# Vector-engine order around the start of the b_B step: the last tile's first-group convolution taps and the eviction of the first b_B unit

A Trainium2 kernel in raw Bass, reviewed for correctness before it was run.

## The reference

~~~python
import jax, jax.numpy as jnp
from jax import lax
import numpy as np
D_MODEL = 1024
BATCH = 1
SEQ = 512
DEPTH = 1
DEC_BATCH = 8
DEC_SEQ = 1
PAST_LEN = 4096
PAGE_SIZE = 128
D_A = D_MODEL
D_B = D_MODEL
GROUP = 128
CONV_A_W = 31
CONV_B_W = 3
CONV_F_W = 3
D_FF = 2816
D_IN = 2 * D_A + 3 * D_B + 2 * D_MODEL
RMS_EPS = 1e-6
LN_EPS = 1e-5
kernel_name = "hybrid_conformer_shortconv_convffn_step"
def _rmsnorm(x, g):
    xf = x.astype(jnp.float32)
    r = lax.rsqrt(jnp.mean(xf * xf, axis=-1, keepdims=True) + RMS_EPS)
    return (xf * r).astype(x.dtype) * g
def _layernorm(x, g, b):
    xf = x.astype(jnp.float32)
    mu = jnp.mean(xf, axis=-1, keepdims=True)
    var = jnp.mean(jnp.square(xf - mu), axis=-1, keepdims=True)
    return ((xf - mu) * lax.rsqrt(var + LN_EPS)).astype(x.dtype) * g + b
def _causal_dwconv(u, buf, w):
    width = w.shape[0]
    full = jnp.concatenate([buf.astype(u.dtype), u], axis=1)
    out = lax.conv_general_dilated(
        full, w[:, None, :].astype(u.dtype), window_strides=(1,), padding="VALID",
        dimension_numbers=("NWC", "WIO", "NWC"), feature_group_count=u.shape[-1])
    new_buf = full[:, full.shape[1] - (width - 1):]
    return out, new_buf
def _layer(x, buf_a, buf_b, buf_f, g_mix, w_in, conv_a_w, conv_a_b, ln_a_g, ln_a_b, w_a_out,
           conv_b_w, w_b_out, w_o, g_ffn, w_up, conv_f_w, w_down):
    h = _rmsnorm(x, g_mix)
    z = jnp.einsum("btd,de->bte", h, w_in)
    splits = np.cumsum([D_A, D_A, D_B, D_B, D_B, D_MODEL]).tolist()
    a_val, a_gate, b_B, b_C, b_x, g_A, g_B = jnp.split(z, splits, axis=-1)
    u = a_val * jax.nn.sigmoid(a_gate)
    v, new_a = _causal_dwconv(u, buf_a, conv_a_w)
    v = _layernorm(v + conv_a_b, ln_a_g, ln_a_b)
    y_a = jnp.einsum("btc,cd->btd", jax.nn.silu(v), w_a_out)
    q, new_b = _causal_dwconv(b_C * b_x, buf_b, conv_b_w)
    y_b = jnp.einsum("btc,cd->btd", b_B * q, w_b_out)
    merged = jax.nn.sigmoid(g_A) * y_a + jax.nn.sigmoid(g_B) * y_b
    x = x + jnp.einsum("btd,de->bte", merged, w_o)
    h2 = _rmsnorm(x, g_ffn)
    f = jnp.einsum("btd,df->btf", h2, w_up)
    f_gate, f_up = jnp.split(f, [D_FF], axis=-1)
    f_conv, new_f = _causal_dwconv(f_gate, buf_f, conv_f_w)
    x = x + jnp.einsum("btf,fd->btd", jax.nn.silu(f_conv) * f_up, w_down)
    return x, new_a, new_b, new_f
def _trunk(x, bufs_a, bufs_b, bufs_f, g_mix, w_in, conv_a_w, conv_a_b, ln_a_g, ln_a_b, w_a_out,
           conv_b_w, w_b_out, w_o, g_ffn, w_up, conv_f_w, w_down, g_final):
    new_a, new_b, new_f = [], [], []
    for l in range(DEPTH):
        x, na, nb, nf = _layer(x, bufs_a[l], bufs_b[l], bufs_f[l], g_mix[l], w_in[l], conv_a_w[l],
                               conv_a_b[l], ln_a_g[l], ln_a_b[l], w_a_out[l], conv_b_w[l], w_b_out[l],
                               w_o[l], g_ffn[l], w_up[l], conv_f_w[l], w_down[l])
        new_a.append(na); new_b.append(nb); new_f.append(nf)
    y = _rmsnorm(x, g_final)
    return y, jnp.stack(new_a), jnp.stack(new_b), jnp.stack(new_f)
def setup_inputs(seed: int = 0) -> dict:
    key = jax.random.key(seed)
    ks = jax.random.split(key, 24)
    f32 = jnp.float32
    nrm = lambda k, shape, s: (jax.random.normal(k, shape, f32) * s)
    return {
        "x_prompt": nrm(ks[0], (BATCH, SEQ, D_MODEL), 1.0),
        "x_sample": nrm(ks[1], (DEC_BATCH, DEC_SEQ, D_MODEL), 1.0),
        "state_conv_a": nrm(ks[2], (DEPTH, DEC_BATCH, CONV_A_W - 1, D_A), 0.5),
        "state_conv_b": nrm(ks[3], (DEPTH, DEC_BATCH, CONV_B_W - 1, D_B), 0.5),
        "state_conv_ffn": nrm(ks[4], (DEPTH, DEC_BATCH, CONV_F_W - 1, D_FF), 1.0),
        "g_mix": 1.0 + nrm(ks[5], (DEPTH, D_MODEL), 0.02),
        "w_in": nrm(ks[6], (DEPTH, D_MODEL, D_IN), D_MODEL ** -0.5),
        "conv_a_w": nrm(ks[7], (DEPTH, CONV_A_W, D_A), CONV_A_W ** -0.5),
        "conv_a_b": nrm(ks[8], (DEPTH, D_A), 0.02),
        "ln_a_g": 1.0 + nrm(ks[9], (DEPTH, D_A), 0.02),
        "ln_a_b": nrm(ks[10], (DEPTH, D_A), 0.02),
        "w_a_out": nrm(ks[11], (DEPTH, D_A, D_MODEL), D_A ** -0.5),
        "conv_b_w": nrm(ks[12], (DEPTH, CONV_B_W, D_B), CONV_B_W ** -0.5),
        "w_b_out": nrm(ks[13], (DEPTH, D_B, D_MODEL), D_B ** -0.5),
        "w_o": nrm(ks[14], (DEPTH, D_MODEL, D_MODEL), D_MODEL ** -0.5),
        "g_ffn": 1.0 + nrm(ks[15], (DEPTH, D_MODEL), 0.02),
        "w_up": nrm(ks[16], (DEPTH, D_MODEL, 2 * D_FF), D_MODEL ** -0.5),
        "conv_f_w": nrm(ks[17], (DEPTH, CONV_F_W, D_FF), CONV_F_W ** -0.5),
        "w_down": nrm(ks[18], (DEPTH, D_FF, D_MODEL), D_FF ** -0.5),
        "g_final": 1.0 + nrm(ks[19], (D_MODEL,), 0.02),
    }
def reference(x_prompt, x_sample, state_conv_a, state_conv_b, state_conv_ffn, g_mix, w_in, conv_a_w,
              conv_a_b, ln_a_g, ln_a_b, w_a_out, conv_b_w, w_b_out, w_o, g_ffn, w_up, conv_f_w,
              w_down, g_final):
    dt = x_prompt.dtype
    zeros_a = jnp.zeros((DEPTH, BATCH, CONV_A_W - 1, D_A), dt)
    zeros_b = jnp.zeros((DEPTH, BATCH, CONV_B_W - 1, D_B), dt)
    zeros_f = jnp.zeros((DEPTH, BATCH, CONV_F_W - 1, D_FF), dt)
    y_prompt, pa, pb, pf = _trunk(x_prompt, zeros_a, zeros_b, zeros_f, g_mix, w_in, conv_a_w, conv_a_b,
                                  ln_a_g, ln_a_b, w_a_out, conv_b_w, w_b_out, w_o, g_ffn, w_up,
                                  conv_f_w, w_down, g_final)
    y_sample, sa, sb, sf = _trunk(x_sample, state_conv_a, state_conv_b, state_conv_ffn, g_mix, w_in,
                                  conv_a_w, conv_a_b, ln_a_g, ln_a_b, w_a_out, conv_b_w, w_b_out, w_o,
                                  g_ffn, w_up, conv_f_w, w_down, g_final)
    return (y_prompt, y_sample, pa, pb, pf, sa, sb, sf)
_drawn_inputs = setup_inputs
def setup_inputs(seed=0):
    import zlib
    import numpy as np
    out = dict(_drawn_inputs(seed))
    spreads = {}
    factors = {'conv_a_b': 4.754, 'ln_a_g': 7.707, 'ln_a_b': 8.0, 'g_ffn': 2.911, 'g_final': 2.836}
    for name, (base, spread) in spreads.items():
        noise = np.random.default_rng([zlib.crc32(name.encode()), seed]).standard_normal(out[name].shape)
        drawn = base * np.exp(spread * noise) if base else spread * noise
        out[name] = __import__('jax').numpy.asarray(drawn.astype(out[name].dtype))
    for name, factor in factors.items():
        out[name] = (out[name] * factor).astype(out[name].dtype)
    return out
~~~

## The kernel before

This version passed the check below.

Parts that the change does not touch are left out, as marked.

~~~python
from contextlib import ExitStack
import concourse.bass as bass
from concourse import mybir
P = 128
ALU = mybir.AluOpType
ACT = mybir.ActivationFunctionType
F32 = mybir.dt.float32
F32R = mybir.dt.float32r
X = mybir.AxisListType.X
RMS_EPS = 1e-6
LN_EPS = 1e-5
RING = 4
POOL_TAPS = 11
DVE_TAPS = (14, 2, 4)
START = 1
def build(nc, x_prompt, x_sample, state_a, state_b, state_f, g_mix, w_in, conv_a_w, conv_a_b, ln_a_g, ln_a_b,
          w_a_out, conv_b_w, w_b_out, w_o, g_ffn, w_up, conv_f_w, w_down, g_final,
          y_prompt, y_sample, a_prompt, b_prompt, f_prompt, a_sample, b_sample, f_sample):
    _, SEQ, D = x_prompt.shape
    B = x_sample.shape[0]
    WA, WB = conv_a_w.shape[1], conv_b_w.shape[1]
    FF = w_down.shape[1]
    KT = D // P
    FT = FF // P
    N = SEQ + B
    H = N // 2
    PADA, PADB = WA - 1, WB - 1
    TT = SEQ // P
    POOL_N, DVE_N = POOL_TAPS, sum(DVE_TAPS)
    TAP_CUTS = [sum(DVE_TAPS[:j]) for j in range(len(DVE_TAPS) + 1)]
    MIX_N = DVE_TAPS[0]
    assert POOL_N + DVE_N == WA
    assert KT == 8 and FT == 22 and WB == 3 and N % 4 == 0 and H <= 512
    C_WA, C_BA, C_LG, C_LB, C_GM, C_GF, C_WB = 0, WA, WA + 1, WA + 2, WA + 3, WA + 4, WA + 5
    C_SB = C_WB + WB
    NC = C_SB + B * PADB
    CF_W = B * PADB
    NCF = CF_W + WB
    G_MIX, G_B, G_BOUT, G_GATE, G_AOUT, G_O, G_UP = 0, 32, 40, 48, 64, 72, 80
    G_DOWN = G_UP + 2 * FT
    KSPLIT = (6, 6, 5, 5)
    KFIRST = (0, 6, 12, 17)
    S_Q, S_V, S_M, S_H, S_G = 0, 8, 16, 24, 32
    SQUARE_STEPS = {2 + j: (2 * j, 2 * j + 1) for j in range(KT // 2)}
    ROOT_STEP = KT - 1
    with ExitStack() as ctx:
        def sb(name, shape, dt=F32, stack=ctx):
            return stack.enter_context(nc.sbuf_tensor(name, shape, dt))
        def sem(name):
            return ctx.enter_context(nc.semaphore(name))
# ... lines 51 to 64 left out
        UW = PADA + N
# ... lines 66 to 68 left out
        FREE = KT * (3 * N + UW) - 2 * (FT - KT) * N
# ... lines 70 to 84 left out
        psum = ctx.enter_context(nc.psum_tensor("psum", [P, 8, 512], F32))
# ... lines 86 to 91 left out
        TOK = [(TT, B)] + [(t, P) for t in range(TT)]
# ... lines 93 to 111 left out
        SH = B * PADA // 2
# ... lines 113 to 147 left out
        def summed(i, k):
            return (POOL_N - 1) * i + k + POOL_N
        def halves(ap):
            return ap.rearrange("p (a b) -> p a b", a=2)
        def tile(t, i, lo=0, hi=None):
            hi = t.shape[2] if hi is None else hi
            return t[:, bass.ds(i, 1), lo:hi].rearrange("p o n -> p (o n)")
        def scal(t, i, c):
            return t[:, bass.ds(i, 1), c:c + 1].rearrange("p o c -> p (o c)")
        def acc(s):
            return psum[:, 2 * (s % 2):2 * (s % 2) + 2, 0:H]
        stat_banks = psum[:, 6:8, 0:H]
        def kview(w, rows=None):
            w = w[0] if rows is None else w[0, rows[0]:rows[1], :]
            return w.rearrange("(k p) n -> p k n", p=P)
        wi = kview(w_in)
        COL = {"a_val": 0, "a_gate": D, "b_B": 2 * D, "b_C": 3 * D, "b_x": 4 * D, "g_A": 5 * D, "g_B": 6 * D}
        block = ctx.enter_context(nc.Block())
        @block.sync
        def _(sp):
# ... lines 168 to 175 left out
            def load(g, s, src, k=KT):
                sp.wait_ge(lo_done, g - (RING - 1))
                sp.dma_start(raw[:, s, 0:k, :], src).then_inc(raw_in[s], 16)
            def pairs(first, names, w, it):
                for s in range(4):
                    c = names[s % 2] + (s // 2) * P + 2 * P * it
# ... lines 182 to 186 left out
            with sp.Fori(1, KT // 2) as it:
                pairs(G_MIX + 8 * it, (COL["a_val"], COL["a_gate"]), wi, it)
                pairs(G_MIX + 8 * it + 4, (COL["b_C"], COL["b_x"]), wi, it)
            def plain(first, w, col):
                with sp.Fori(0, KT // RING) as it:
                    for s in range(RING):
# ... lines 193 to 218 left out
        def _(pool):
# ... lines 220 to 230 left out
            for i in range(KT):
                part = gate_a[:, i, 0:SEQ]
                for k in range(1, POOL_N):
                    pool.wait_ge(prod_in, POOL_N * i + k + 1)
                    pool.wait_ge(pool_sum, summed(i, k - 1))
                    pool.tensor_tensor(part, part, prods[:, k - 1, :], ALU.add).then_inc(pool_sum, 1)
        @block.scalar
        def _(sc):
            for started in (tail_b_done, win_done, fg_tail, silu_done, y_squared):
                sc.sem_inc(started, START)
            def hi_split(g, s, k=KT, first=False):
                if first:
                    sc.wait_ge(raw_in[s], 16)
# ... lines 244 to 247 left out
            def evict(g, t, out, func):
                sc.wait_ge(mm_done, g + 1)
                sc.wait_ge(evicted, out_of(t - 1))
                sc.activation(halves(out), acc(g_slot[0]), func).then_inc(evicted, 1)
            g_slot = [0]
            def act_hi_split(out, src, sem_, value, scale=None):
                sc.wait_ge(sem_, value)
                if scale is None:
# ... lines 256 to 267 left out
            sc.wait_ge(cst_turned, 1)
            sc.activation(cst[:, :, :], psum[:, 6, 0:KT * NC].rearrange("p (t c) -> p t c", c=NC), ACT.Copy).then_inc(cst_done, 1)
            sc.activation(rms_inv[:, SEQ:N], psum[:, 6, KT * NC:KT * NC + B], ACT.Copy).then_inc(rms_copied, 1)
            sc.wait_ge(x_turned, TT + 1)
            sc.activation(xT[:, 0:KT // 2, SEQ - P:SEQ], psum[:, 2 * (TT % 3), :].rearrange("p (k n) -> p k n", k=4),
                          ACT.Copy).then_inc(xT_half, 1)
            sc.wait_ge(rms_spread, TT + 1)
            sc.activation(rms_inv[:, 0:SEQ], psum[:, 7, 0:SEQ], ACT.Copy).then_inc(rms_copied, 1)
            hi_split(0, 0, first=True)
            for k in range(KT):
# ... lines 278 to 283 left out
            sc.activation(rs, ms, ACT.Sigmoid).then_inc(table_set, 1)
            def products(i, first, last):
                for k in range(first, last):
                    if k == 0:
                        sc.wait_ge(u_done, START + i + 1)
                        out = tile(gate_a, i, 0, SEQ)
                    else:
                        sc.wait_ge(pool_sum, summed(i - 1, k))
                        out = prods[:, k - 1, :]
                    sc.activation(out, tile(u, i, k, k + SEQ), ACT.Copy, scale=scal(cst, i, C_WA + k)).then_inc(prod_in, 1)
            prod_cuts = {2: ((0, 0, 4),), 3: ((0, 4, 8),), 4: ((0, 8, POOL_N), (1, 0, 1)), 5: ((1, 1, 4),), 6: ((1, 4, 8),),
                         7: ((1, 8, POOL_N),)}
            with sc.Fori(0, KT // 2) as it:
                for s in range(8):
# ... lines 298 to 309 left out
                    if s in (5, 7):
                        sc.wait_ge(evicted, out_of(g))
                        sc.activation(tail_b[:, :, bass.ds(i, 1)].rearrange("p r o -> p (r o)"), cx[:, SEQ:SEQ + PADB + B],
                                      ACT.Copy).then_inc(tail_b_done, 1)
            sc.wait_ge(u_done, START + KT)
            sc.dma_start(st_row, state_a[0].rearrange("b k c -> (b k) c")[:, 0:P].rearrange("(h p) c -> p h c", h=2)).then_inc(state_in, 16)
            for c, n, first in ((0, PADA, SEQ), (PADA * KT, B, PADA + SEQ)):
                sc.activation(a_pack[:, c:c + n * KT].rearrange("p (r t) -> p t r", t=KT), u[:, :, first:first + n],
                              ACT.Copy).then_inc(a_packed, 1)
            def state_tile(i, last=False):
                sc.wait_ge(state_turned, i + 1)
                sc.wait_ge(win_conv, START + 3 * i)
                sc.activation(win[:, :, 0:PADA], psum[:, 4, 0:B * PADA].rearrange("p (b k) -> p b k", k=PADA),
                              ACT.Copy).then_inc(win_done, 1)
                sc.activation(win[:, :, PADA:WA].rearrange("p b k -> p (b k)"), tile(u, i, PADA + SEQ, UW),
                              ACT.Copy).then_inc(win_done, 1)
                if not last:
                    src = state_a[0].rearrange("b k c -> (b k) c")[:, bass.ds(P * i + P, P)]
                    sc.dma_start(st_row, src.rearrange("(h p) c -> p h c", h=2)).then_inc(state_in, 16)
            def b_step(i, s, last=False):
                sc.wait_ge(pool_sum, summed(KT - 1, POOL_N - 1))
                act_hi_split(tile(mid, 2 * i), t2, evicted, out_of(G_B + i))
# ... lines 332 to 358 left out
            def gate_step(it, s):
# ... lines 360 to 362 left out
                if s % 2 == 0:
                    evict(g, g, tile(gate_a, i), ACT.Sigmoid)
                else:
                    sc.wait_ge(yb_gated, START + i)
# ... lines 367 to 373 left out
            def swish(t):
                sc.wait_ge(v_norm, t + 1)
                sc.wait_ge(prod_done, START + t)
                sc.activation(t0, v[:, t, :], ACT.Sigmoid, scale=cst[:, t, C_LG:C_LG + 1],
                              bias=cst[:, t, C_LB:C_LB + 1]).then_inc(v_sig, 1)
                sc.activation(v[:, t, :], v[:, t, :], ACT.Identity, scale=cst[:, t, C_LG:C_LG + 1],
                              bias=cst[:, t, C_LB:C_LB + 1]).then_inc(v_affine, 1)
            for step in range(2 * KT):
                if step == 2:
                    sc.wait_ge(v_done, KT)
                    sc.wait_ge(win_done, START + 2 * KT)
                    sc.dma_start(frow[0:CF_W, :], state_f[0].rearrange("b k c -> (b k) c")).then_inc(frows_in, 16)
                    sc.dma_start(frow[CF_W:NCF, :], conv_f_w[0]).then_inc(frows_in, 16)
# ... lines 387 to 396 left out
                if step >= KT:
                    t = step - KT
                    act_hi_split(mid[:, 2 * t, :], t2, prod_done, START + t + 1)
                    if t + 1 < KT:
                        swish(t + 1)
                gate_step(step // RING, step % RING)
                if step == ROOT_STEP:
                    swish(0)
            with sc.Fori(0, KT // RING) as it:
                for s in range(RING):
                    i = RING * it + s
                    act_hi_split(tile(act, 2 * i), t2, prod_done, START + KT + i + 1)
                    hi_split(G_AOUT + RING + i, s)
            with sc.Fori(0, KT // RING) as it:
                for s in range(RING):
                    i = RING * it + s
                    sc.wait_ge(ssum_done, START + KT + i)
                    act_hi_split(tile(mid, 2 * i), tile(xT, i), evicted, out_of(G_O + i), scal(cst, i, C_GF))
                    sc.activation(t0, tile(xT, i), ACT.Square).then_inc(squared, 1)
                    hi_split(G_O + RING + i, s)
            sc.wait_ge(var_eps, 2)
            sc.activation(rinv, rinv, ACT.Sqrt).then_inc(var_root, 1)
            sc.activation(rs, ms, ACT.Silu).then_inc(table_set, 1)
            with sc.Fori(0, FT // 2) as it:
                for s in range(RING):
                    g = G_UP + RING * it + s
                    i = 2 * it + s // 2
                    hi_split(g + RING, s)
                    if s % 2 == 0:
                        sc.wait_ge(evicted, out_of(g))
                        sc.activation(tail_f[:, :, bass.ds(i, 1)].rearrange("p r o -> p (r o)"),
                                      cx[:, SEQ:SEQ + PADB + B], ACT.Copy).then_inc(fg_tail, 1)
                        sc.wait_ge(conv_f, START + 6 * i + 6)
                        sc.wait_ge(prod_done, START + 2 * KT + i)
                        sc.activation(t1, t0, ACT.Silu).then_inc(silu_done, 1)
                    else:
                        act_hi_split(tile(act, 2 * i), t2, prod_done, START + 2 * KT + i + 1)
            sc.wait_ge(mm_done, G_DOWN)
            sc.dma_start(gf_row[:, :], g_final.rearrange("(o d) -> o d", o=1).broadcast_to([P, D])).then_inc(gf_in, 16)
            nf, hb = PADB * FT, B // 2
            sc.wait_ge(act_lo, START + S_G + FT)
            for j in range(3):
                sc.wait_ge(f_turned, j + 1)
# ... lines 440 to 448 left out
            def y_square(n, par):
                for t in range(TT + 1):
                    rows = P if t < TT else B
                    src = psum[:, 4 + 2 * par, t * P:(t + 1) * P] if t < TT else psum[0:B, 5 + 2 * par, 0:P]
                    sc.activation(sq_junk[0:rows, t * P:(t + 1) * P], src, ACT.Square,
                                  accum_out=y_sq[0:rows, t, bass.ds(n, 1)]).then_inc(y_squared, 1)
            def down_split(n, s):
                hi_split(G_DOWN + RING * n + RING + s, s, KSPLIT[s])
            sc.wait_ge(y_sq_set, 1)
            for s in range(RING):
                down_split(0, s)
            with sc.Fori(0, KT // 2 - 1) as it:
                for par in range(2):
                    n = 2 * it + par
# ... lines 463 to 481 left out
        def _(ve):
            for started in (y_scaled, u_done, conv_b, win_conv, vsum_done, ssum_done, yb_gated, prod_done, conv_f, act_lo):
                ve.sem_inc(started, START)
            ve.sem_inc(evicted, out_of(-1))
            ve.memset(stat[:, :], 1.0).then_inc(stat_set, 1)
            def lo_split(g, s, k=KT, first=False):
                ve.wait_ge(hi_done, g + 1)
                if not first:
                    ve.wait_ge(mm_done, g - (RING - 1))
                ve.tensor_tensor(w_lo[:, s, 0:k, :], raw[:, s, 0:k, :], w_hi[:, s, 0:k, :], ALU.subtract).then_inc(lo_done, 1)
            def act_lo_split(out, src, hi, a):
                ve.wait_ge(act_hi, a + 1)
                ve.tensor_tensor(out, src, hi, ALU.subtract).then_inc(act_lo, 1)
            def out_of_psum(g, t):
                ve.wait_ge(mm_done, g + 1)
                ve.wait_ge(evicted, out_of(t - 1))
            def copy_xT(j):
                t, n = TOK[j]
                ve.wait_ge(x_turned, j + 1)
                pair = 2 * (j % 3)
                ve.tensor_scalar(xT[:, :, t * P:t * P + n].rearrange("p (b k) n -> p b k n", b=2),
                                 psum[:, pair:pair + 2, :].rearrange("p b (k n) -> p b k n", k=4)[:, :, :, 0:n],
                                 1.0, None, ALU.mult).then_inc(xT_done, 1)
            ve.memset(unit_row, 1.0).then_inc(unit_set, 1)
            ve.wait_ge(ident_set, 2)
            for j, (t, n) in enumerate(TOK):
                ve.wait_ge(x_squared, j + 1)
                ve.tensor_scalar(ms[0:n, t:t + 1], stat[0:n, 18 + t:19 + t], 1.0 / D, RMS_EPS, ALU.mult, ALU.add).then_inc(x_mean, 1)
                if 0 < j < TT:
                    copy_xT(j - 1)
                ve.wait_ge(x_root, j + 1)
                ve.reciprocal(rs[0:n, t:t + 1], rs[0:n, t:t + 1]).then_inc(x_inv, 1)
                ve.wait_ge(x_inv, j + 1)
                ve.tensor_scalar(diag[t][0:n, 0:n], ident[0:n, 0:n], rs[0:n, t:t + 1], None, ALU.mult).then_inc(diag_done, 1)
            copy_xT(TT - 1)
            ve.wait_ge(x_turned, TT + 1)
            ve.tensor_scalar(xT[:, KT // 2:KT, SEQ - P:SEQ], psum[:, 2 * (TT % 3) + 1, :].rearrange("p (k n) -> p k n", k=4),
                             1.0, None, ALU.mult).then_inc(xT_done, 1)
            ve.wait_ge(xT_done, TT + 1)
            ve.wait_ge(xT_half, 1)
# ... lines 522 to 524 left out
            for k in range(KT):
                if k >= 4:
                    ve.wait_ge((h_lo_even, h_lo_odd)[k % 2], k // 2 - 1)
                ve.scalar_tensor_tensor(out=h_tmp[k % 4], in0=xT[:, k, :], scalar=cst[:, k, C_GM:C_GM + 1], in1=rms_inv,
                                        op0=ALU.mult, op1=ALU.mult).then_inc(hg_done, 1)
                if k % 2 == 1:
                    ve.wait_ge(h_hi, k)
                    ve.tensor_tensor(act[:, 2 * k - 1, :], h_tmp[(k - 1) % 4], act[:, 2 * k - 2, :],
                                     ALU.subtract).then_inc(h_lo_even, 1)
            for s in range(RING):
                lo_split(s, s, first=True)
            def taps(i, first, last):
                for k in range(first, last):
                    group = max(j for j in range(len(DVE_TAPS)) if TAP_CUTS[j] <= k)
                    for lo, hi in ((0, SEQ // 2), (SEQ // 2, SEQ)):
                        src, w = tile(u, i, POOL_N + k + lo, POOL_N + k + hi), scal(cst, i, C_WA + POOL_N + k)
                        out = tile(v, i, lo, hi)
                        if k == 0:
                            ve.wait_ge(u_done, START + i + 1)
                            ve.tensor_scalar(out, src, w, scal(cst, i, C_BA), ALU.mult, ALU.add).then_inc(dve_tap, 1)
                            continue
                        if k > TAP_CUTS[group]:
                            ve.wait_ge(dve_tap, 2 * (KT * TAP_CUTS[group] + DVE_TAPS[group] * i + k - TAP_CUTS[group]) +
                                       (-1 if lo == 0 else 0))
                        ve.scalar_tensor_tensor(out=out, in0=src, scalar=w, in1=out, op0=ALU.mult,
                                                op1=ALU.add).then_inc(dve_tap, 1)
            def narrow(i, out_main, out_side, w, w_c, state, s_c, done):
                for k in range(WB):
                    wk = scal(w, i, w_c + k)
                    side = cx[:, PADB + SEQ:PADB + N] if k == PADB else \
                        state[:, bass.ds(i, 1), s_c + k:s_c + B * PADB:PADB].rearrange("p o b -> p (o b)")
                    for j, (out, src) in enumerate(((out_main, cx[:, k:k + SEQ]), (out_side, side))):
                        if k == 0:
                            ve.tensor_scalar(out, src, wk, None, ALU.mult).then_inc(done, 1)
                        else:
                            ve.wait_ge(done, START + 6 * i + 2 * k + j - 1)
                            ve.scalar_tensor_tensor(out=out, in0=src, scalar=wk, in1=out, op0=ALU.mult,
                                                    op1=ALU.add).then_inc(done, 1)
            cuts = {0: ((-1, 9, MIX_N),), 1: ((0, 0, 4),), 2: ((0, 4, 9),), 3: ((0, 9, 12),), 4: ((0, 12, MIX_N), (1, 0, 2)),
                    5: ((1, 2, 3),), 6: ((1, 3, 8),), 7: ((1, 8, 9),)}
            def mix_steps(it, first=False):
                for s in range(8):
                    g = G_MIX + 8 * it + s
                    i = 2 * it + (s % 4) // 2
                    if s in (1, 3):
                        ve.wait_ge(evicted, out_of(g))
                        ve.tensor_tensor(tile(u, i, PADA, UW), t0, t1, ALU.mult).then_inc(u_done, 1)
                    if s in (5, 7):
                        out_of_psum(g, g)
                        ve.wait_ge(tail_b_done, START + i)
                        ve.wait_ge(conv_b, START + 6 * i)
                        ve.tensor_tensor(halves(cx[:, PADB:PADB + N]), acc(s), halves(t0), ALU.mult).then_inc(evicted, 1)
                    lo_split(g + RING, s % RING)
                    if s in (5, 7):
                        ve.wait_ge(evicted, out_of(g))
                        narrow(i, tile(y_b, i, 0, SEQ), tile(y_b, i, SEQ, N), cst, C_WB, cst, C_SB, conv_b)
                    for tile_less, a, b in cuts[s]:
                        if not (first and tile_less < 0):
                            taps(2 * it + tile_less, a, b)
            mix_steps(0, first=True)
            with ve.Fori(1, KT // 2) as it:
                mix_steps(it)
            taps(KT - 1, cuts[0][0][1], MIX_N)
            ve.wait_ge(dve_tap, 2 * KT * TAP_CUTS[1])
            with ve.Fori(0, KT // RING) as it:
                for s in range(RING):
                    i = RING * it + s
                    out_of_psum(G_B + i, G_B + i)
                    ve.wait_ge(act_lo, START + i)
                    ve.wait_ge(conv_b, START + 6 * KT)
                    ve.tensor_tensor(halves(t2), acc(s), halves(tile(y_b, i)), ALU.mult).then_inc(evicted, 1)
                    taps(i, TAP_CUTS[1], TAP_CUTS[1] + 1)
                    act_lo_split(tile(mid, 2 * i + 1), t2, tile(mid, 2 * i), S_Q + i)
                    lo_split(G_B + RING + i, s)
                    ve.wait_ge(win_done, START + 2 * i + 2)
                    wa = cst[:, bass.ds(i, 1), C_WA:C_WA + WA].broadcast_to([P, B, WA])
                    ve.tensor_tensor(win_w, win, wa, ALU.mult).then_inc(win_conv, 1)
                    ve.wait_ge(win_conv, START + 3 * i + 1)
                    ve.tensor_reduce(win_sum, win_w, X, ALU.add).then_inc(win_conv, 1)
                    taps(i, TAP_CUTS[1] + 1, TAP_CUTS[2])
                    ve.wait_ge(win_conv, START + 3 * i + 2)
                    ve.tensor_scalar(tile(v, i, SEQ, N), win_sum, scal(cst, i, C_BA), None, ALU.add).then_inc(win_conv, 1)
            ve.wait_ge(tail_b_done, START + KT)
            ve.memset(vsum, 0.0).then_inc(sum_zero, 1)
            ve.wait_ge(sum_zero, 1)
            ve.wait_ge(dve_tap, 2 * KT * TAP_CUTS[2])
            ve.wait_ge(win_conv, START + 3 * KT)
            with ve.Fori(0, KT // RING) as it:
                for s in range(RING):
                    i = RING * it + s
                    taps(i, TAP_CUTS[2], DVE_N)
                    lo_split(G_BOUT + RING + i, s)
                    ve.wait_ge(pool_sum, summed(i, POOL_N - 1))
                    ve.wait_ge(dve_tap, 2 * (KT * TAP_CUTS[2] + DVE_TAPS[2] * (i + 1)))
                    ve.tensor_tensor(tile(v, i, 0, SEQ), tile(v, i, 0, SEQ), tile(gate_a, i, 0, SEQ), ALU.add).then_inc(v_done, 1)
                    ve.wait_ge(v_done, i + 1)
                    ve.wait_ge(vsum_done, START + i)
                    ve.tensor_tensor(vsum, vsum, tile(v, i), ALU.add).then_inc(vsum_done, 1)
            ve.memset(ones, 1.0 / D).then_inc(sum_zero, 1)
            ve.memset(ssum, 0.0).then_inc(sum_zero, 1)
            ve.wait_ge(sum_zero, 3)
            def gate_step(it, s):
                g = G_GATE + RING * it + s
                if s % 2 == 1:
                    i = 2 * it + s // 2
                    ve.wait_ge(evicted, out_of(g))
                    ve.tensor_tensor(tile(y_b, i), tile(y_b, i), t1, ALU.mult).then_inc(yb_gated, 1)
                lo_split(g + RING, s)
            def square_sum(t, at):
                ve.wait_ge(squared, at + t + 1)
                ve.wait_ge(ssum_done, START + at + t)
                ve.tensor_tensor(ssum, ssum, t0, ALU.add).then_inc(ssum_done, 1)
            def root(n, eps):
                ve.wait_ge(var_done, n)
                ve.tensor_scalar(halves(rinv), stat_banks, eps, None, ALU.add).then_inc(var_eps, 1)
                ve.wait_ge(var_root, n)
                ve.reciprocal(rinv, rinv).then_inc(rinv_done, 1)
                ve.wait_ge(rinv_done, n)
            for step in range(2 * KT):
                if step in SQUARE_STEPS:
                    if step == min(SQUARE_STEPS):
                        ve.wait_ge(mean_done, 1)
                    for t in SQUARE_STEPS[step]:
                        ve.tensor_tensor(halves(v[:, t, :]), halves(v[:, t, :]), stat_banks, ALU.subtract).then_inc(centred, 1)
                if step == ROOT_STEP:
                    ve.wait_ge(frow_turned, 1)
                    root(1, LN_EPS)
                    ve.memset(ssum, 0.0).then_inc(sum_zero, 1)
                    ve.tensor_tensor(v[:, 0, :], v[:, 0, :], rinv, ALU.mult).then_inc(v_norm, 1)
                if step >= KT:
                    t = step - KT
                    ve.wait_ge(v_affine, t + 1)
                    ve.wait_ge(act_lo, START + S_V + t)
                    ve.tensor_tensor(t2, v[:, t, :], t0, ALU.mult).then_inc(prod_done, 1)
                    if t + 1 < KT:
                        ve.tensor_tensor(v[:, t + 1, :], v[:, t + 1, :], rinv, ALU.mult).then_inc(v_norm, 1)
                    act_lo_split(mid[:, 2 * t + 1, :], t2, mid[:, 2 * t, :], S_V + t)
                if step in SQUARE_STEPS:
                    square_sum(SQUARE_STEPS[step][0], 0)
# ... lines 664 to 666 left out
            ve.wait_ge(yb_gated, START + KT)
            with ve.Fori(0, KT // RING) as it:
                for s in range(RING):
                    i = RING * it + s
                    g = G_AOUT + i
                    out_of_psum(g, g)
                    ve.wait_ge(prod_done, START + KT + i)
                    ve.tensor_tensor(halves(t1), acc(s), halves(tile(gate_a, i)), ALU.mult).then_inc(evicted, 1)
                    ve.wait_ge(evicted, out_of(g))
                    ve.wait_ge(act_lo, START + S_M + i)
                    ve.tensor_tensor(t2, t1, tile(y_b, i), ALU.add).then_inc(prod_done, 1)
                    act_lo_split(tile(act, 2 * i + 1), t2, tile(act, 2 * i), S_M + i)
                    lo_split(g + RING, s)
            ve.wait_ge(sum_zero, 4)
            with ve.Fori(0, KT // RING) as it:
                for s in range(RING):
                    i = RING * it + s
                    g = G_O + i
                    out_of_psum(g, g)
                    ve.tensor_tensor(halves(tile(xT, i)), acc(s), halves(tile(xT, i)), ALU.add).then_inc(evicted, 1)
                    ve.wait_ge(act_hi, S_H + i + 1)
                    ve.wait_ge(evicted, out_of(g))
                    ve.scalar_tensor_tensor(out=tile(mid, 2 * i + 1), in0=tile(xT, i), scalar=scal(cst, i, C_GF),
                                            in1=tile(mid, 2 * i), op0=ALU.mult, op1=ALU.subtract).then_inc(act_lo, 1)
                    square_sum(i, KT)
                    lo_split(g + RING, s)
            root(2, RMS_EPS)
            ve.memset(cx[:, 0:PADB], 0.0).then_inc(sum_zero, 1)
            ve.wait_ge(sum_zero, 5)
            ve.wait_ge(cst_f_done, 1)
            with ve.Fori(0, FT // 2) as it:
                for s in range(RING):
                    g = G_UP + RING * it + s
                    i = 2 * it + s // 2
                    out_of_psum(g, g)
                    if s % 2 == 0:
                        ve.wait_ge(fg_tail, START + i)
                        ve.wait_ge(conv_f, START + 6 * i)
                        ve.wait_ge(silu_done, START + i)
                        ve.tensor_tensor(halves(cx[:, PADB:PADB + N]), acc(s), halves(rinv), ALU.mult).then_inc(evicted, 1)
                        ve.wait_ge(evicted, out_of(g))
                        narrow(i, t0[:, 0:SEQ], t0[:, SEQ:N], cst_f, CF_W, cst_f, 0, conv_f)
                        lo_split(g + RING, s)
                    else:
                        ve.tensor_tensor(halves(up_n), acc(s), halves(rinv), ALU.mult).then_inc(evicted, 1)
                        ve.wait_ge(evicted, out_of(g))
                        ve.wait_ge(silu_done, START + i + 1)
                        ve.wait_ge(act_lo, START + S_G + i)
                        ve.tensor_tensor(t2, up_n, t1, ALU.mult).then_inc(prod_done, 1)
                        lo_split(g + RING, s)
                        act_lo_split(tile(act, 2 * i + 1), t2, tile(act, 2 * i), S_G + i)
            def down_split(n, s):
                lo_split(G_DOWN + RING * n + RING + s, s, KSPLIT[s])
            def down_out(n, par):
                ve.wait_ge(mm_done, G_DOWN + RING * n + RING)
                ve.wait_ge(evicted, out_of(G_DOWN + n - 1))
                ve.wait_ge(y_turned, START + n)
                ve.tensor_tensor(halves((t0, t1)[par]), acc(par), halves(tile(xT, n)), ALU.add).then_inc(evicted, 1)
            def y_scale(n, par):
                ve.wait_ge(y_turned, START + n + 1)
                at = bass.ds(P * n, P)
                ve.tensor_tensor(y[:, 0:TT, at], psum[:, 4 + 2 * par, :].rearrange("p (t c) -> p t c", c=P),
                                 gf_row[:, at].rearrange("p (o c) -> p o c", o=1).broadcast_to([P, TT, P]),
                                 ALU.mult).then_inc(y_scaled, 1)
                ve.tensor_tensor(y[0:B, TT, at], psum[0:B, 5 + 2 * par, 0:P], gf_row[0:B, at], ALU.mult).then_inc(y_scaled, 1)
            ve.memset(y_sq, 1.0).then_inc(y_sq_set, 1)
            for s in range(RING - 1):
# ... lines 734 to 736 left out
            ve.wait_ge(gf_in, 16)
            with ve.Fori(0, KT // 2 - 1) as it:
                for par in range(2):
                    n = 2 * it + par
# ... lines 741 to 749 left out
            ve.wait_ge(y_squared, START + (TT + 1) * KT)
            ve.tensor_reduce(stat[:, 18:18 + TT + 1], y_sq, X, ALU.add).then_inc(y_sum, 1)
            ve.wait_ge(y_sum, 1)
            ve.tensor_scalar(ms, stat[:, 18:18 + TT + 1], 1.0 / D, RMS_EPS, ALU.mult, ALU.add).then_inc(y_stat, 1)
            ve.wait_ge(y_root, 1)
            ve.reciprocal(rs, rs).then_inc(y_inv, 1)
            ve.wait_ge(y_inv, 1)
            ve.wait_ge(y_scaled, START + 2 * KT)
            for t, n in TOK[0:TT - 1]:
                ve.tensor_scalar(y[0:n, t, :], y[0:n, t, :], rs[0:n, t:t + 1], None, ALU.mult).then_inc(y_done, 1)
        @block.tensor
        def _(pe):
# ... lines 762 to 784 left out
            spread_rms(TT)
            def unit(g, s, rhs, t=None, dst=None, ks=range(KT), first=True, final=True, done=None,
                     midway=None):
                t = g if t is None else t
                dst = s if dst is None else dst
                if first:
                    pe.wait_ge(evicted, out_of(t - 2))
                pe.wait_ge(hi_done, g + 1)
                a = psum[:, 2 * (dst % 2):2 * (dst % 2) + 2, 0:H]
                for j, k in enumerate(ks):
                    if done is not None:
                        pe.wait_ge(*done(k))
                    for part in range(2):
                        for h in range(2):
                            pe.matmul(a[:, h, :], w_hi[:, s, j, :], rhs[:, 2 * k + part, h * H:(h + 1) * H],
                                      start=first and j == 0 and part == 0, stop=False)
                if midway is not None:
                    midway()
                lo_pass(g, s, rhs, a, ks, final)
            def lo_pass(g, s, rhs, a, ks=range(KT), final=True):
                pe.wait_ge(lo_done, g + 1)
                for j, k in enumerate(ks):
                    for h in range(2):
                        last = pe.matmul(a[:, h, :], w_lo[:, s, j, :], rhs[:, 2 * k, h * H:(h + 1) * H],
                                         start=False, stop=final and j == len(ks) - 1)
                last.then_inc(mm_done, 1)
            def first_units():
# ... lines 812 to 814 left out
                for k in range(KT):
                    pe.wait_ge((h_lo_even, h_lo_odd)[k % 2], k // 2 + 1)
                    for s in range(2):
                        if k == 0:
                            pe.wait_ge(hi_done, s + 1)
                        for part in range(2):
                            for h in range(2):
                                pe.matmul(a[s][:, h, :], w_hi[:, s, k, :], act[:, 2 * k + part, h * H:(h + 1) * H],
                                          start=k == 0 and part == 0, stop=False)
                for s in range(2):
                    lo_pass(s, s, act, a[s])
# ... lines 826 to 829 left out
            def tiles_from(a):
                return lambda k: (act_lo, START + a + 1 + k)
            first_units()
            for s in range(2, 8):
# ... lines 834 to 837 left out
            def b_unit(i, s):
                unit(G_B + i, s, act)
                pe.wait_ge(state_in, 16 * i + 16)
                pe.wait_ge(win_done, START + 2 * i)
                for h in range(2):
                    last = pe.transpose(psum[:, 4, h * SH:(h + 1) * SH], st_row[:, h, :], ident[0:SH, 0:SH])
# ... lines 844 to 857 left out
            for step in range(KT):
# ... lines 859 to 863 left out
                if step == min(SQUARE_STEPS) + 1:
                    pe.wait_ge(frows_in, 32)
                    pe.wait_ge(win_done, START + 2 * KT)
                    for k in range(FT):
                        last = pe.transpose(psum[:, 4, k * NCF:(k + 1) * NCF], frow[:, k * P:(k + 1) * P], ident[0:NCF, 0:NCF])
# ... lines 869 to 896 left out
            def turn(n, par):
                pe.wait_ge(evicted, out_of(G_DOWN + n))
                src = (t0, t1)[par]
                for t in range(TT):
                    pe.transpose(psum[:, 4 + 2 * par, t * P:(t + 1) * P], src[:, t * P:(t + 1) * P], ident[:, :])
                pe.transpose(psum[0:B, 5 + 2 * par, 0:P], src[:, SEQ:N], ident[:, :]).then_inc(y_turned, 1)
            def down(n, par, turned=None):
                for s in range(RING):
                    unit(G_DOWN + RING * n + s, s, act, t=G_DOWN + n, dst=par,
# ... lines 906 to 922 left out
_INS = ['x_prompt', 'x_sample', 'state_conv_a', 'state_conv_b', 'state_conv_ffn', 'g_mix', 'w_in', 'conv_a_w',
        'conv_a_b', 'ln_a_g', 'ln_a_b', 'w_a_out', 'conv_b_w', 'w_b_out', 'w_o', 'g_ffn', 'w_up', 'conv_f_w',
        'w_down', 'g_final']
def kernel(**inputs):
# ... lines 927 to 932 left out
    for name in _INS:
        a = np.ascontiguousarray(inputs[name])
        arrays[f"in_{name}"] = a
        args.append(nc.dram_tensor(f"in_{name}", a.shape, mb.dt.from_np(a.dtype), kind="ExternalInput").ap())
# ... lines 937 to 942 left out
    for i, shape in enumerate(outs):
        args.append(nc.dram_tensor(f"out_{i}", shape, mb.dt.float32, kind="ExternalOutput").ap())
# ... lines 945 to 948 left out
~~~

## The change

The vector engine used to finish the last five first-group taps of channel tile 7 before it evicted the first b_B matmul unit, so the tensor and scalar engines waited for that eviction. The body of the b_B loop becomes a helper, `b_step`, and its first call issues the taps after the eviction, so the scalar engine's split and later matmuls can run underneath them. The first four steps are unrolled with constant indices so that only step 0 carries the extra work, and the remaining four run in `ve.Fori(1, KT // RING)`.

~~~diff
--- before.py
+++ after.py
@@ -583,28 +583,32 @@
                             taps(2 * it + tile_less, a, b)
             mix_steps(0, first=True)
             with ve.Fori(1, KT // 2) as it:
                 mix_steps(it)
-            taps(KT - 1, cuts[0][0][1], MIX_N)
-            ve.wait_ge(dve_tap, 2 * KT * TAP_CUTS[1])
-            with ve.Fori(0, KT // RING) as it:
-                for s in range(RING):
-                    i = RING * it + s
-                    out_of_psum(G_B + i, G_B + i)
-                    ve.wait_ge(act_lo, START + i)
-                    ve.wait_ge(conv_b, START + 6 * KT)
-                    ve.tensor_tensor(halves(t2), acc(s), halves(tile(y_b, i)), ALU.mult).then_inc(evicted, 1)
-                    taps(i, TAP_CUTS[1], TAP_CUTS[1] + 1)
-                    act_lo_split(tile(mid, 2 * i + 1), t2, tile(mid, 2 * i), S_Q + i)
-                    lo_split(G_B + RING + i, s)
-                    ve.wait_ge(win_done, START + 2 * i + 2)
-                    wa = cst[:, bass.ds(i, 1), C_WA:C_WA + WA].broadcast_to([P, B, WA])
-                    ve.tensor_tensor(win_w, win, wa, ALU.mult).then_inc(win_conv, 1)
-                    ve.wait_ge(win_conv, START + 3 * i + 1)
-                    ve.tensor_reduce(win_sum, win_w, X, ALU.add).then_inc(win_conv, 1)
-                    taps(i, TAP_CUTS[1] + 1, TAP_CUTS[2])
-                    ve.wait_ge(win_conv, START + 3 * i + 2)
-                    ve.tensor_scalar(tile(v, i, SEQ, N), win_sum, scal(cst, i, C_BA), None, ALU.add).then_inc(win_conv, 1)
+            def b_step(i, s, first=False):
+                out_of_psum(G_B + i, G_B + i)
+                ve.wait_ge(act_lo, START + i)
+                ve.wait_ge(conv_b, START + 6 * KT)
+                ve.tensor_tensor(halves(t2), acc(s), halves(tile(y_b, i)), ALU.mult).then_inc(evicted, 1)
+                if first:
+                    taps(KT - 1, cuts[0][0][1], MIX_N)
+                    ve.wait_ge(dve_tap, 2 * KT * TAP_CUTS[1])
+                taps(i, TAP_CUTS[1], TAP_CUTS[1] + 1)
+                act_lo_split(tile(mid, 2 * i + 1), t2, tile(mid, 2 * i), S_Q + i)
+                lo_split(G_B + RING + i, s)
+                ve.wait_ge(win_done, START + 2 * i + 2)
+                wa = cst[:, bass.ds(i, 1), C_WA:C_WA + WA].broadcast_to([P, B, WA])
+                ve.tensor_tensor(win_w, win, wa, ALU.mult).then_inc(win_conv, 1)
+                ve.wait_ge(win_conv, START + 3 * i + 1)
+                ve.tensor_reduce(win_sum, win_w, X, ALU.add).then_inc(win_conv, 1)
+                taps(i, TAP_CUTS[1] + 1, TAP_CUTS[2])
+                ve.wait_ge(win_conv, START + 3 * i + 2)
+                ve.tensor_scalar(tile(v, i, SEQ, N), win_sum, scal(cst, i, C_BA), None, ALU.add).then_inc(win_conv, 1)
+            for s in range(RING):
+                b_step(s, s, first=s == 0)
+            with ve.Fori(1, KT // RING) as it:
+                for s in range(RING):
+                    b_step(RING * it + s, s)
             ve.wait_ge(tail_b_done, START + KT)
             ve.memset(vsum, 0.0).then_inc(sum_zero, 1)
             ve.wait_ge(sum_zero, 1)
             ve.wait_ge(dve_tap, 2 * KT * TAP_CUTS[2])
~~~

## The check

The check is the build for the chip, then a run in the instruction-level simulator with its race detector on. The run must end, and the outputs must be finite and agree with the reference within bounds. The ways it can end:

A. it passes
B. a data race: two accesses to the same memory (SBUF, PSUM or DRAM) that nothing orders, a PSUM bank conflict among them
C. a semaphore race: a wait that different increments can meet, or an increment or clear that is not ordered with a wait and can change what the wait sees
D. deadlock or hang: instructions wait on each other for ever, whether the build finds the cycle, the simulator stops, or the run times out
E. NaN or inf turns up in an output or on the way
F. wrong values: finite, but they differ from the reference by more than the check allows
G. a read of memory that was never written or still holds another tile's data, or an access out of bounds
H. the build refuses the kernel: no space, an operand or instruction that the hardware rules do not allow, or a check of the builder such as low-precision accumulation
I. the chip stops the program with an error

## The review, before the run

The arithmetic is unchanged. What moves is one eviction, which now precedes ten vector instructions (`taps(KT - 1, 9, 14)`, two halves each) and one wait. The questions are what that eviction needed from the taps, and what other engines inferred from it.

**Deadlock.** The first eviction waits for four things.
- `mm_done` must reach 33. Unit 32 needs `lo_done` and `hi_done` at 33. The last mix step has g = 31 and calls `lo_split(35)`, so the vector side is already issued. The visible scalar mix code does not depend on `dve_tap`.
- `evicted` must reach `out_of(31)`, which the vector engine itself posted in step s = 7.
- `act_lo` must reach START, its initial value.
- `conv_b` must reach START + 48. Eight `narrow` calls of six increments give that, all before this point.

None of these needs the moved taps. The taps wait only on `dve_tap`, which only the vector engine increments in the code shown. Next, `act_lo_split` waits for `act_hi`, which needs the scalar engine to see `out_of(G_B)` and the final `pool_sum`. Pool needs only products and `u`. `lo_split(36)` needs `mm_done` 33, already met. No cycle.

**Counts on `dve_tap`.** Program order of its increments is the same. Tiles 0–6 give 7·28 = 196, and tile 7 with k = 0..8 gives 18, so 214 stand before the moved taps. At k = 9 the low half waits for 2·(98+9)−1 = 213 and the high half for 214. Both are satisfiable, and each covers the same half's preceding tap. After k = 13 the count is 224, which equals `2 * KT * TAP_CUTS[1]`. That wait still stands ahead of `taps(i, TAP_CUTS[1], TAP_CUTS[1] + 1)`, whose first tap of a group has no wait of its own. The read of `v` tile 0 after group 0 is therefore ordered.

**Lost transitive ordering.** `evicted >= out_of(G_B)` no longer implies that the tile 7 group-0 taps are done. Those taps read `u` and `cst` and update `v`. All three stay live through groups 1 and 2 for every tile, so nobody may reuse that memory this early. The scalar engine's write of `mid` is guarded by `sc.wait_ge(pool_sum, summed(KT - 1, POOL_N - 1))`, independent of the taps.

**`t2`.** It is written earlier in time, but the removed predecessors gave no cross-engine ordering, because the taps synchronise only with `dve_tap` here. `t2` is live together with `t0`, `t1`, `cx` and `mid` elsewhere, so an overlap with those is excluded. Its later writes wait for `act_lo`, and the intervening taps do not touch it. Its read in `act_lo_split` follows `act_hi`.

**PSUM.** `acc(0)` is read after `mm_done`. The tensor engine reuses it only after `evicted >= out_of(t - 2)`. An earlier eviction only releases it sooner.

**Window path.** `win_w`, `win_sum` and the v side columns keep the chain START+3i+1, +2, +3. Each step still contributes three increments, 24 in all, matching the later `START + 3 * KT`.

**Trip coverage and build.** The static steps are i = 0..3. `Fori(1, 2)` is one trip, i = 4..7. Weight slot `s` and parity are unchanged. Constant indices through `bass.ds(i, 1)` were already used by `mix_steps(0, first=True)`, and the broadcast view of `cst` has the same shape. The moved taps use `cuts[0][0][1]` = 9 and run once, because `first=s == 0`.

**Numerics and initialisation.** Every `v` element receives the same taps in the same order, and no new read precedes its write.

The place that deserves the least trust is the early write of `t2`. The allocation lines are not shown, and an alias with the pool's `prods` would be exposed sooner. The old version had no vector wait on `pool_sum` there either and passed, and `mid` is the buffer the scalar engine protects.

Chances: A 93%, B 2%, C 1%, D 2%, E 0.3%, F 0.7%, G 0.3%, H 0.6%, I 0.1%.

Forecast: A.

## The result

The version passed the check.

## Why

The change moves one PSUM eviction ahead of ten vector instructions, their own `dve_tap` waits, and one more wait. It holds because that eviction needs nothing from the moved taps. No line shown takes the eviction as a sign that those taps have finished.

**Counts on `dve_tap`.** Before the moved call, tiles 0 to 6 have posted 7 × 28 = 196. Tile 7 with k = 0 to 8 has posted 18, so the total is 214. At k = 9 the two halves wait for 213 and 214, which are the same halves of k = 8. After k = 13 the count is 224, the value of `ve.wait_ge(dve_tap, 2 * KT * TAP_CUTS[1])`. That wait still stands before `taps(i, TAP_CUTS[1], TAP_CUTS[1] + 1)`, whose tap opens a group and has no wait of its own.

A small slip here would have been to put the whole `if first:` block, taps and wait together, one line lower, after that group-1 tap. The total would then start at 216. The low half of k = 10 waits for 215, which would already be met, so `dve_tap` would no longer order it behind k = 9 on the same bytes of `v` (not run).

A second slip would have been to leave the wait for 224 above `b_step` and move only the taps. The waiter would stand first in vector program order, and the taps that raise 214 to 224 would come after it on the same engine. The wait would never be met (not run).

**What the earlier eviction releases.** The scalar engine may now split `t2` into `mid` while the taps run. Its own guard, `sc.wait_ge(pool_sum, summed(KT - 1, POOL_N - 1))`, does not depend on the taps. The taps read `u` and `cst` and update `v`, and they never write `t2`. The vector engine reads the split only after `ve.wait_ge(act_hi, a + 1)`.

The tensor engine may start unit 34 in banks 0 and 1. It waits for `out_of(t - 2)`, which is the eviction of unit 32 and the last read of those banks. The taps touch no PSUM.

**No cycle.** The eviction waits for `mm_done` 33, `evicted` at `out_of(31)`, `act_lo` at START and `conv_b` at START + 48. All are met from work issued before the taps. `lo_split(36)` waits for `hi_done` 37 and `mm_done` 33. No scalar, pool or tensor line shown waits on `dve_tap`.

**Trips.** Four unrolled steps cover i = 0 to 3, and `ve.Fori(1, KT // RING)` makes one trip for i = 4 to 7. `win_conv` still gains 3 × 8 = 24. `first=s == 0` runs the moved taps once. Passing `first=True` in all four unrolled steps would have added taps 9 to 13 of tile 7 four times (not run).

**Not settled.** The allocation lines are left out, so whether `prods` shares storage with `t2` or `mid` cannot be read off. The clean race detector run says only that no unordered conflict was found. No timing is shown, so the gain from the move is unknown.

## On a chip

The simulator pass says nothing here about whether the earlier eviction saves time on a chip. The page "VectorE: DVE Perf Modes" of the Trainium skill reports stale reads between consecutive dependent vector instructions without a semaphore. Two taps on the same half have the other half's tap between them, and the page also reports that one intervening vector instruction removed the stale reads it measured, so it does not show that these taps would read stale data without their waits. The `dve_tap` waits remain the stated ordering, and by the code the moved taps keep them. No chip run is shown.

## The review in hindsight

The forecast was right. The deciding step was to split the question in two: what the eviction needs, and what other engines inferred from it. The review then worked the `dve_tap` numbers through: 214 before the moved taps, 213 and 214 for the first two waits, 224 at the end. It also noticed that the first tap of a group has no wait of its own, and that the 224 wait still stands ahead of it.

There is a real gap. The review says "`lo_split(36)` needs `mm_done` 33, already met", but `lo_split` also begins with `ve.wait_ge(hi_done, g + 1)`, that is `hi_done` 37. That wait depends on the scalar engine's split for unit 36 and belonged in the deadlock argument. It closes the same way, since no scalar line shown waits on `dve_tap` and the relative order of `act_lo_split` and `lo_split` did not change.

The doubt about `t2` and `prods` was reasonable, and the left-out allocation lines could not close it.

## What to carry to other kernels

When an instruction that posts a semaphore moves ahead of others on its engine, list what it waits for, then list what its waiters took for granted about the instructions it passed. Recount any running counter shared by the moved instructions with real numbers, and look for instructions that rely on an earlier blanket wait because they have none of their own. When a loop's first trip is unrolled to hold extra work, check that the remaining trips cover the rest exactly once and that the extra work runs once.
